# Mix phase: weight and gate splits shared between ScalarE and GpSimd, with the projection tiles, PSUM units and vector work put in a new order

A Trainium2 kernel in raw Bass, reviewed for correctness before it was run.

## The reference

~~~python
import jax, jax.numpy as jnp
from jax import lax
import numpy as np
D_MODEL = 1024
BATCH = 1
SEQ = 1024
DEPTH = 1
N_META = 16
D_MIX = D_MODEL
LRU_WIDTH = D_MIX // 2
LRU_HEADS = 8
LRU_HEAD_DIM = LRU_WIDTH // LRU_HEADS
LRU_CONV = 4
LRU_C = 8.0
MLA_HEADS = 8
QK_NOPE = 64
QK_ROPE = 32
QK_DIM = QK_NOPE + QK_ROPE
V_DIM = (D_MIX - LRU_WIDTH) // MLA_HEADS
Q_LORA = 256
KV_LORA = 128
ROPE_THETA = 10000.0
Q_BLOCK = 128
D_FF = 2816
FFN_CONV = 3
EPS = 1e-6
NEG_INF = -1e30
IN_COLS = 2 * LRU_WIDTH + Q_LORA + KV_LORA + QK_ROPE
kernel_name = "hymba_rglru_mla_convglu_encoder"
def rmsnorm(x, g):
    xf = x.astype(jnp.float32)
    y = xf * lax.rsqrt(jnp.mean(xf * xf, axis=-1, keepdims=True) + EPS)
    return (y * g.astype(jnp.float32)).astype(x.dtype)
def dwconv(x, w, b, left):
    K = w.shape[0]
    T = x.shape[1]
    xp = jnp.pad(x, ((0, 0), (left, K - 1 - left), (0, 0)))
    y = xp[:, 0:T] * w[0]
    for k in range(1, K):
        y = y + xp[:, k:k + T] * w[k]
    return y + b
def rope(x, pos):
    R = x.shape[-1]
    inv_freq = ROPE_THETA ** (-jnp.arange(0, R, 2, dtype=jnp.float32) / R)
    ang = pos[:, None] * inv_freq[None, :]
    cos = jnp.cos(ang)[:, None, :]
    sin = jnp.sin(ang)[:, None, :]
    xf = x.astype(jnp.float32)
    x1, x2 = xf[..., :R // 2], xf[..., R // 2:]
    out = jnp.concatenate([x1 * cos - x2 * sin, x1 * sin + x2 * cos], axis=-1)
    return out.astype(x.dtype)
def _lin_combine(left, right):
    a1, b1 = left
    a2, b2 = right
    return a1 * a2, a2 * b1 + b2
def rg_lru_bidir(xc, w_a, b_a, w_x, b_x, lam):
    B, T, W = xc.shape
    xf = xc.astype(jnp.float32)
    xh = xf.reshape(B, T, LRU_HEADS, LRU_HEAD_DIM)
    r = jax.nn.sigmoid(jnp.einsum('bthi,nhij->nbthj', xh, w_a.astype(jnp.float32)).reshape(2, B, T, W)
                       + b_a.astype(jnp.float32)[:, None, None, :])
    i = jax.nn.sigmoid(jnp.einsum('bthi,nhij->nbthj', xh, w_x.astype(jnp.float32)).reshape(2, B, T, W)
                       + b_x.astype(jnp.float32)[:, None, None, :])
    log_a = -LRU_C * r * jax.nn.softplus(-lam.astype(jnp.float32))[:, None, None, :]
    a = jnp.exp(log_a)
    u = jnp.sqrt(-jnp.expm1(2.0 * log_a)) * (i * xf[None])
    _, h_fwd = lax.associative_scan(_lin_combine, (a[0], u[0]), axis=1)
    _, h_bwd = lax.associative_scan(_lin_combine, (a[1], u[1]), axis=1, reverse=True)
    return (h_fwd + h_bwd).astype(xc.dtype)
def block_attention(q, k, v):
    B, T, H, Dk = q.shape
    n_blocks = -(-T // Q_BLOCK)
    T_pad = n_blocks * Q_BLOCK
    pad = ((0, 0), (0, T_pad - T), (0, 0), (0, 0))
    q, k, v = jnp.pad(q, pad), jnp.pad(k, pad), jnp.pad(v, pad)
    key_valid = jnp.arange(T_pad) < T
    scale = 1.0 / np.sqrt(Dk).astype(np.float32)
    qb = q.reshape(B, n_blocks, Q_BLOCK, H, Dk).transpose(1, 0, 2, 3, 4)
    def one_block(qblk):
        s = jnp.einsum('bqhd,bkhd->bhqk', qblk, k).astype(jnp.float32) * scale
        s = jnp.where(key_valid[None, None, None, :], s, NEG_INF)
        p = jax.nn.softmax(s, axis=-1).astype(v.dtype)
        return jnp.einsum('bhqk,bkhd->bqhd', p, v)
    o = lax.map(one_block, qb)
    o = o.transpose(1, 0, 2, 3, 4).reshape(B, T_pad, H, v.shape[-1])
    return o[:, :T]
def setup_inputs(seed: int = 0) -> dict:
    key = jax.random.key(seed)
    ks = jax.random.split(key, 32)
    f32 = jnp.float32
    def nrm(k, shape, fan_in):
        return jax.random.normal(k, shape, f32) * (fan_in ** -0.5)
    def gain(k, shape):
        return 1.0 + 0.02 * jax.random.normal(k, shape, f32)
    L = DEPTH
    a0 = jax.random.uniform(ks[10], (L, 2, LRU_WIDTH), f32, 0.9, 0.999)
    return {
        "x": jax.random.normal(ks[0], (BATCH, SEQ, D_MODEL), f32),
        "meta_tokens": jax.random.normal(ks[1], (N_META, D_MODEL), f32),
        "norm_mix_g": gain(ks[2], (L, D_MODEL)),
        "w_in": nrm(ks[3], (L, D_MODEL, IN_COLS), D_MODEL),
        "conv_lru_w": nrm(ks[4], (L, LRU_CONV, LRU_WIDTH), LRU_CONV),
        "conv_lru_b": 0.01 * jax.random.normal(ks[5], (L, LRU_WIDTH), f32),
        "lru_w_a": nrm(ks[6], (L, 2, LRU_HEADS, LRU_HEAD_DIM, LRU_HEAD_DIM), LRU_HEAD_DIM),
        "lru_b_a": 0.1 * jax.random.normal(ks[7], (L, 2, LRU_WIDTH), f32),
        "lru_w_x": nrm(ks[8], (L, 2, LRU_HEADS, LRU_HEAD_DIM, LRU_HEAD_DIM), LRU_HEAD_DIM),
        "lru_b_x": 0.1 * jax.random.normal(ks[9], (L, 2, LRU_WIDTH), f32),
        "lru_lambda": jnp.log(a0) - jnp.log1p(-a0),
        "lru_gate_g": gain(ks[11], (L, LRU_WIDTH)),
        "q_latent_g": gain(ks[12], (L, Q_LORA)),
        "w_uq": nrm(ks[13], (L, Q_LORA, MLA_HEADS * QK_DIM), Q_LORA),
        "kv_latent_g": gain(ks[14], (L, KV_LORA)),
        "w_ukv": nrm(ks[15], (L, KV_LORA, MLA_HEADS * (QK_NOPE + V_DIM)), KV_LORA),
        "q_norm_g": gain(ks[16], (L, QK_DIM)),
        "k_norm_g": gain(ks[17], (L, QK_DIM)),
        "mla_out_g": gain(ks[18], (L, MLA_HEADS * V_DIM)),
        "w_out": nrm(ks[19], (L, D_MIX, D_MODEL), D_MIX),
        "norm_ffn_g": gain(ks[20], (L, D_MODEL)),
        "w_ffn_up": nrm(ks[21], (L, D_MODEL, 2 * D_FF), D_MODEL),
        "conv_ffn_w": nrm(ks[22], (L, FFN_CONV, D_FF), FFN_CONV),
        "conv_ffn_b": 0.01 * jax.random.normal(ks[23], (L, D_FF), f32),
        "w_ffn_down": nrm(ks[24], (L, D_FF, D_MODEL), D_FF),
    }
def reference(x, meta_tokens, norm_mix_g, w_in, conv_lru_w, conv_lru_b, lru_w_a, lru_b_a,
              lru_w_x, lru_b_x, lru_lambda, lru_gate_g, q_latent_g, w_uq, kv_latent_g, w_ukv,
              q_norm_g, k_norm_g, mla_out_g, w_out, norm_ffn_g, w_ffn_up, conv_ffn_w,
              conv_ffn_b, w_ffn_down):
    B = x.shape[0]
    meta = jnp.broadcast_to(meta_tokens.astype(x.dtype)[None], (B, N_META, D_MODEL))
    h = jnp.concatenate([meta, x], axis=1)
    T = h.shape[1]
    pos = jnp.arange(T, dtype=jnp.float32)
    splits = np.cumsum([LRU_WIDTH, LRU_WIDTH, Q_LORA, KV_LORA]).tolist()
    for l in range(DEPTH):
        hn = rmsnorm(h, norm_mix_g[l])
        proj = hn @ w_in[l]
        x_lru, g_lru, c_q, c_kv, k_pe = jnp.split(proj, splits, axis=-1)
        xc = dwconv(x_lru, conv_lru_w[l], conv_lru_b[l], left=LRU_CONV // 2)
        y_lru = rg_lru_bidir(xc, lru_w_a[l], lru_b_a[l], lru_w_x[l], lru_b_x[l], lru_lambda[l])
        y_lru = y_lru * jax.nn.gelu(g_lru)
        q = (rmsnorm(c_q, q_latent_g[l]) @ w_uq[l]).reshape(B, T, MLA_HEADS, QK_DIM)
        kv = (rmsnorm(c_kv, kv_latent_g[l]) @ w_ukv[l]).reshape(B, T, MLA_HEADS, QK_NOPE + V_DIM)
        k_nope, v = kv[..., :QK_NOPE], kv[..., QK_NOPE:]
        k_rope = jnp.broadcast_to(k_pe[:, :, None, :], (B, T, MLA_HEADS, QK_ROPE))
        k = jnp.concatenate([k_nope, k_rope], axis=-1)
        q = rmsnorm(q, q_norm_g[l])
        k = rmsnorm(k, k_norm_g[l])
        q = jnp.concatenate([q[..., :QK_NOPE], rope(q[..., QK_NOPE:], pos)], axis=-1)
        k = jnp.concatenate([k[..., :QK_NOPE], rope(k[..., QK_NOPE:], pos)], axis=-1)
        y_mla = block_attention(q, k, v).reshape(B, T, MLA_HEADS * V_DIM)
        y = jnp.concatenate([rmsnorm(y_lru, lru_gate_g[l]), rmsnorm(y_mla, mla_out_g[l])], axis=-1)
        h = h + y @ w_out[l]
        hn = rmsnorm(h, norm_ffn_g[l])
        gate, up = jnp.split(hn @ w_ffn_up[l], 2, axis=-1)
        gate = dwconv(gate, conv_ffn_w[l], conv_ffn_b[l], left=FFN_CONV // 2)
        h = h + (jax.nn.silu(gate) * up) @ w_ffn_down[l]
    return h[:, N_META:]
_drawn_inputs = setup_inputs
def setup_inputs(seed=0):
    import zlib
    import numpy as np
    out = dict(_drawn_inputs(seed))
    spreads = {}
    factors = {'lru_b_a': 4.846,
     'lru_b_x': 3.138,
     'lru_gate_g': 5.191,
     'q_latent_g': 5.53,
     'kv_latent_g': 3.043,
     'q_norm_g': 5.045,
     'k_norm_g': 5.48,
     'mla_out_g': 5.512,
     'norm_ffn_g': 5.176,
     'conv_ffn_b': 8.0}
    for name, (base, spread) in spreads.items():
        noise = np.random.default_rng([zlib.crc32(name.encode()), seed]).standard_normal(out[name].shape)
        drawn = base * np.exp(spread * noise) if base else spread * noise
        out[name] = __import__('jax').numpy.asarray(drawn.astype(out[name].dtype))
    for name, factor in factors.items():
        out[name] = (out[name] * factor).astype(out[name].dtype)
    return out
~~~

## The kernel before

This version passed the check below.

Parts that the change does not touch are left out, as marked.

~~~python
from contextlib import ExitStack
import numpy as np
import concourse.bass as bass
from concourse import mybir
F32 = mybir.dt.float32
F32R = mybir.dt.float32r
ACT = mybir.ActivationFunctionType
ALU = mybir.AluOpType
AX = mybir.AxisListType
P = 128
D = 1024
KD = D // P
META = 16
SEQ = 1024
T = META + SEQ
XT = SEQ // P
NT = XT + 1
LRU = 512
LF = LRU // P
TAPS = 4
LRU_C = 8.0
HEADS = 8
NOPE, ROPE = 64, 32
QK = NOPE + ROPE
VD = 64
QL, KVL = 256, 128
FF = 2816
NFF = FF // P
EPS = 1e-6
CH = [(0, 348), (348, 346), (694, 346)]
WORD = 4
def token_rows(i):
    return (P, META + P * i) if i < XT else (META, 0)
COLS = {}
# ... lines 35 to 39 left out
NCOL = _at
class Place:
    BASE = 16512
# ... lines 43 to 55 left out
def chain(eng, sem):
# ... lines 57 to 61 left out
    return link
def split_products(nc, out, w_h, w_l, x_h, x_l, first, last):
    nc.tensor.matmul(out, w_h, x_h, start=first, stop=False)
    nc.tensor.matmul(out, w_h, x_l, start=False, stop=False)
    return nc.tensor.matmul(out, w_l, x_h, start=False, stop=last)
M_SMALL = 0
M_YL = 1400
M_A = M_YL + LF * T
# ... lines 70 to 81 left out
def mix_phase(nc, place, con, yl, cq, kpe_fm, psum, dram, sem):
# ... lines 83 to 96 left out
    A = [place(f"lru_a{d}", at + T * d, (T,)) for d in range(2)]
    W = [place(f"lru_w{d}", at + T * (2 + d), (T,)) for d in range(2)]
    X = [place(f"lru_x{d}", at + T * (4 + d), (T,)) for d in range(2)]
    S = [place(f"lru_s{d}", at + T * (6 + d), (T,)) for d in range(2)]
    xt = [place(f"xt{b}", at + T * b, (T,)) for b in range(4)]
    sq = [place(f"xsq{b}", at + T * (4 + b), (T,)) for b in range(2)]
    acc = place("xacc", at + T * 6, (T,)); at += 8 * T
    assert at <= M_CQ, (at, M_CQ)
    gw_raw = place("gw_raw", M_YL, (4 * LF, P))
    par = con["par"]
    def col(name, i):
        return par[:, COLS[name] + i:COLS[name] + i + 1]
    tiles = [("x", 0), ("x", 1), ("g", 0), ("g", 1), ("x", 2), ("g", 2), ("x", 3), ("g", 3),
             ("c", 0), ("c", 1), ("c", 2), ("k", 0)]
    first_col = {"x": 0, "g": LRU, "c": 2 * LRU, "k": 2 * LRU + QL + KVL}
    order = [("x", 0), ("x", 1), ("s", 0), ("g", 0), ("G", 0), ("g", 1), ("G", 1), ("x", 2), ("g", 2), ("G", 2),
             ("x", 3), ("g", 3), ("G", 3), ("c", 0), ("c", 1), ("c", 2), ("k", 0)]
    units = []
    for kind, f in order:
        if kind == "G":
            units += [(kind, f, d, w, c) for d in range(2) for w in range(2) for c in range(3)]
        else:
            units += [(kind, f, c) for c in range(3)]
    at_unit = {u: n for n, u in enumerate(units)}
    dve_reads = [("s", 0, 0), ("s", 0, 1), ("x", 0, 0), ("x", 0, 1), ("s", 0, 2), ("x", 0, 2)]
    dve_reads += [u for u in units if u[0] != "G" and u not in dve_reads]
    act_reads = [u for u in units if u[0] == "G"]
    def bank(u):
        return psum[at_unit[u] % 8]
    def wait_unit(eng, u):
        eng.wait_ge(sem["unit_done"], at_unit[u] + 1)
    def wait_bank(eng, u):
        n = at_unit[u] - 8
        if n >= 0:
            v = units[n]
            if v[0] == "G":
                eng.wait_ge(sem["unit_read_act"], act_reads.index(v) + 1)
            else:
                eng.wait_ge(sem["unit_read_dve"], dve_reads.index(v) + 1)
    def wait_tile(eng, n):
        kind, f = tiles[n]
        eng.wait_ge(sem["unit_done"], at_unit[(kind, f, 2)] + 1)
    with nc.Block() as block:
        @block.sync
        def _(sp):
            sp.dma_start(par, dram["par"]).then_inc(sem["par_in"], 16)
            def load_x(k):
                if k >= 4:
# ... lines 145 to 147 left out
            def load_w(n):
                if n >= 2:
                    sp.wait_ge(sem["w_split"], n - 1)
                cols = ROPE if tiles[n][0] == "k" else P
                c0 = first_col[tiles[n][0]] + P * tiles[n][1]
                sp.dma_start(w_raw[n % 2][:, :, 0:cols],
                             dram["w_in"].rearrange("(k p) n -> p k n", p=P)[:, :, c0:c0 + cols])\
                  .then_inc(sem["w_in"][n % 2], 16)
            load_x(0)
            load_w(0)
            load_x(1)
            load_w(1)
            for k in range(2, KD):
                load_x(k)
            sp.dma_start(gw_raw, dram["gate_w"]).then_inc(sem["gw_in"], 16)
            for n, name in enumerate(["ident", "gqk", "rope_c", "rope_s"]):
                sp.dma_start(con[name], dram[name]).then_inc(sem["con_in"], 16)
            for n in range(2, len(tiles)):
                load_w(n)
        @block.gpsimd
        def _(pool):
            link = chain(pool, sem["pool_link"])
            nc.gpsimd.memset(con["ones"], 1.0).then_inc(sem["ones"], 1)
            nc.gpsimd.memset(xpad[:, 0:2], 0.0).then_inc(sem["pads"], 1)
            nc.gpsimd.memset(xpad[:, T + 2:T + 3], 0.0).then_inc(sem["pads"], 1)
            def split_w(n):
                cols = ROPE if tiles[n][0] == "k" else P
                pool.wait_ge(sem["w_in"][n % 2], 16 * (n // 2 + 1))
                if n >= 2:
                    wait_tile(pool, n - 2)
                raw = w_raw[n % 2][:, :, 0:cols]
                link(nc.gpsimd.tensor_copy(w_h[n % 2][:, :, 0:cols], raw))
                nc.gpsimd.tensor_tensor(w_l[n % 2][:, :, 0:cols], raw, f32(w_h[n % 2][:, :, 0:cols]),
                                        ALU.subtract).then_inc(sem["w_split"], 1)
            def split_gates():
                pool.wait_ge(sem["gw_in"], 16)
                link(nc.gpsimd.tensor_copy(gw_h, gw_raw))
                nc.gpsimd.tensor_tensor(gw_l, gw_raw, f32(gw_h), ALU.subtract).then_inc(sem["gw_split"], 1)
            def low_xc(f):
                pool.wait_ge(sem["xc_hi"], f + 1)
                nc.gpsimd.tensor_tensor(xc_l, xc[f % 2], f32(xc_h), ALU.subtract).then_inc(sem["xc_lo"], 1)
            def square_a(f):
                if f:
                    pool.wait_ge(sem["y_lru"], f)
                for d in range(2):
                    pool.wait_ge(sem["a_ready"], 2 * f + d + 1)
                    nc.gpsimd.tensor_tensor(S[d], A[d], A[d], ALU.mult).then_inc(sem["a_sq"], 1)
            def join(f):
                pool.wait_ge(sem["scanned"], 2 * f + 2)
                link(nc.gpsimd.tensor_tensor(S[0], S[0], S[1], ALU.add))
                pool.wait_ge(sem["gelu"], f + 1)
                if f == 0:
                    pool.wait_ge(sem["gw_split"], 1)
                nc.gpsimd.tensor_tensor(yl[:, f, :], S[0], gel[f % 2], ALU.mult).then_inc(sem["y_lru"], 1)
            split_w(0)
            split_w(1)
            split_gates()
            split_w(2)
            low_xc(0)
            split_w(3)
            square_a(0)
            low_xc(1)
            for f in range(LF):
                if f < LF:
                    split_w(4 + 2 * f)
                    split_w(5 + 2 * f)
                join(f)
                if f + 1 < LF:
                    square_a(f + 1)
                if f + 2 < LF:
                    low_xc(f + 2)
        @block.scalar
        def _(act):
            link = chain(act, sem["act_link"])
            act.wait_ge(sem["par_in"], 16)
            for k in range(KD):
                act.wait_ge(sem["xt_in"][k % 4], 16 * (k // 4 + 1))
                nc.scalar.activation(xn_h[:, k, :], xt[k % 4], ACT.Copy, scale=col("mix_g", k)).then_inc(sem["x_hi"], 1)
                if k >= 2:
                    act.wait_ge(sem["x_acc"], k - 1)
                nc.scalar.activation(sq[k % 2], xt[k % 4], ACT.Square).then_inc(sem["x_sq"], 1)
            lam = par[:, COLS["lam"]:COLS["lam"] + 2 * LF]
            link(nc.scalar.activation(con["lam_t"][:, 0, :], lam, ACT.Abs))
            nc.scalar.activation(con["lam_t"][:, 1, :], con["lam_t"][:, 0, :], ACT.Exp, scale=-1.0).then_inc(sem["lam_e"], 1)
            for c, (c0, cn) in enumerate(CH):
                act.wait_ge(sem["unit_read_dve"], dve_reads.index(("s", 0, c)) + 1)
                nc.scalar.activation(rb[:, c0:c0 + cn], rb[:, c0:c0 + cn], ACT.Sqrt).then_inc(sem["std"], 1)
            for f in range(LF):
                act.wait_ge(sem["conv"], f + 1)
                if f:
                    act.wait_ge(sem["unit_done"], at_unit[("G", f - 1, 1, 1, 2)] + 1)
                nc.scalar.activation(xc_h, xc[f % 2], ACT.Copy).then_inc(sem["xc_hi"], 1)
                act.wait_ge(sem["unit_read_dve"], dve_reads.index(("g", f, 2)) + 1)
                nc.scalar.activation(gel[f % 2], gel[f % 2], ACT.Gelu_apprx_tanh).then_inc(sem["gelu"], 1)
                if f == 0:
                    act.wait_ge(sem["lam_done"], 1)
                for d in range(2):
                    if f:
                        act.wait_ge(sem["scanned"], 2 * (f - 1) + d + 1)
                    for w, out in ((0, A[d]), (1, X[d])):
                        hb = con["hb"][:, 4 * f + 2 * d + w:4 * f + 2 * d + w + 1]
                        for c, (c0, cn) in enumerate(CH):
                            wait_unit(act, ("G", f, d, w, c))
                            nc.scalar.activation(out[:, c0:c0 + cn], bank(("G", f, d, w, c))[:, 0:cn], ACT.Tanh,
                                                 bias=hb, scale=0.5).then_inc(sem["unit_read_act"], 1)
                    act.wait_ge(sem["unit_read_act"], 12 * f + 6 * d + 6)
                    p4 = con["sp4"][:, 2 * f + d:2 * f + d + 1]
                    n4 = con["sp4n"][:, 2 * f + d:2 * f + d + 1]
                    link(nc.scalar.activation(W[d], A[d], ACT.Tanh, bias=p4, scale=p4))
                    nc.scalar.activation(A[d], A[d], ACT.Exp, bias=n4, scale=n4).then_inc(sem["a_ready"], 1)
                for d in range(2):
                    act.wait_ge(sem["var_lru"], 2 * f + d + 1)
                    nc.scalar.activation(W[d], W[d], ACT.Sqrt).then_inc(sem["sqrt_lru"], 1)
        @block.vector
        def _(dve):
            link = chain(dve, sem["dve_link"])
            dve.wait_ge(sem["par_in"], 16)
            for k in range(KD):
                dve.wait_ge(sem["x_hi"], k + 1)
                nc.vector.scalar_tensor_tensor(out=xn_l[:, k, :], in0=xt[k % 4], scalar=col("mix_g", k),
                                               in1=f32(xn_h[:, k, :]), op0=ALU.mult, op1=ALU.subtract)\
                  .then_inc(sem["x_lo"], 1)
                dve.wait_ge(sem["x_sq"], k + 1)
                if k == 0:
                    nc.vector.tensor_copy(acc, sq[0]).then_inc(sem["x_acc"], 1)
                else:
                    dve.wait_ge(sem["x_acc"], k)
                    nc.vector.tensor_tensor(acc, acc, sq[k % 2], ALU.add).then_inc(sem["x_acc"], 1)
            link(nc.vector.tensor_scalar(con["hb"], par[:, COLS["gate_b"]:COLS["gate_b"] + 4 * LF], 0.5, None, ALU.mult))
            lt = con["lam_t"]
            z, e, w, w2, s, m = (lt[:, i, :] for i in (0, 1, 2, 3, 4, 5))
            dve.wait_ge(sem["lam_e"], 1)
            lam = par[:, COLS["lam"]:COLS["lam"] + 2 * LF]
            link(nc.vector.tensor_scalar(m, lam, -1.0, 0.0, ALU.mult, ALU.max))
            link(nc.vector.tensor_scalar(w2, e, 2.0, None, ALU.add))
            link(nc.vector.reciprocal(w, w2))
            link(nc.vector.tensor_tensor(w, w, e, ALU.mult))
            link(nc.vector.tensor_tensor(w2, w, w, ALU.mult))
            n_terms = 10
            link(nc.vector.tensor_scalar(s, w2, 1.0 / (2 * n_terms + 1), 1.0 / (2 * n_terms - 1), ALU.mult, ALU.add))
            for j in range(n_terms - 2, -1, -1):
                link(nc.vector.tensor_tensor(s, s, w2, ALU.mult))
                link(nc.vector.tensor_scalar(s, s, 1.0 / (2 * j + 1), None, ALU.add))
            link(nc.vector.tensor_tensor(s, s, w, ALU.mult))
            link(nc.vector.scalar_tensor_tensor(out=s, in0=s, scalar=2.0, in1=m, op0=ALU.mult, op1=ALU.add))
            link(nc.vector.tensor_scalar(con["sp4"], s, LRU_C / 2, None, ALU.mult))
            nc.vector.tensor_scalar(con["sp4n"], s, -LRU_C / 2, None, ALU.mult).then_inc(sem["lam_done"], 1)
            def variance(c):
                c0, cn = CH[c]
                wait_unit(dve, ("s", 0, c))
                nc.vector.tensor_scalar(rb[:, c0:c0 + cn], bank(("s", 0, c))[:, 0:cn], 1.0 / D, EPS,
                                        ALU.mult, ALU.add).then_inc(sem["unit_read_dve"], 1)
            def scale_rows(c):
                c0, cn = CH[c]
                dve.wait_ge(sem["std"], c + 1)
                link(nc.vector.reciprocal(rb[:, c0:c0 + cn], rb[:, c0:c0 + cn]))
            def read(u, out, m=P):
                c0, cn = CH[u[-1]]
                wait_unit(dve, u)
                nc.vector.tensor_tensor(out[:, c0:c0 + cn], bank(u)[0:m, 0:cn], rb[0:m, c0:c0 + cn], ALU.mult)\
                  .then_inc(sem["unit_read_dve"], 1)
            def done_reading(u):
                dve.wait_ge(sem["unit_read_dve"], dve_reads.index(u) + 1)
            def conv(f):
                done_reading(("x", f, 2))
                if f >= 2:
# ... lines 314 to 316 left out
                for k in range(1, TAPS):
                    ins = nc.vector.scalar_tensor_tensor(out=xc[f % 2], in0=xpad[:, k:k + T], scalar=taps[k],
                                                         in1=xc[f % 2], op0=ALU.mult, op1=ALU.add)
                    if k < TAPS - 1:
                        link(ins)
                ins.then_inc(sem["conv"], 1)
                dve.wait_ge(sem["conv"], f + 1)
            def read_gate(f):
                if f >= 2:
# ... lines 326 to 328 left out
            def recurrence(f):
                for d in range(2):
                    dve.wait_ge(sem["a_sq"], 2 * f + d + 1)
                    nc.vector.scalar_tensor_tensor(out=W[d], in0=S[d], scalar=1.0, in1=W[d], op0=ALU.add, op1=ALU.mult)\
                      .then_inc(sem["var_lru"], 1)
                    link(nc.vector.scalar_tensor_tensor(out=X[d], in0=X[d], scalar=1.0, in1=xc[f % 2],
                                                        op0=ALU.add, op1=ALU.mult))
                for d in range(2):
                    dve.wait_ge(sem["sqrt_lru"], 2 * f + d + 1)
                    link(nc.vector.scalar_tensor_tensor(out=X[d], in0=W[d], scalar=0.5, in1=X[d],
                                                        op0=ALU.mult, op1=ALU.mult))
# ... lines 340 to 346 left out
            scale_rows(0)
            dve.wait_ge(sem["pads"], 2)
            read(("x", 0, 0), xpad[:, 2:])
            scale_rows(1)
            read(("x", 0, 1), xpad[:, 2:])
            variance(2)
            scale_rows(2)
            read(("x", 0, 2), xpad[:, 2:])
            conv(0)
            for f in range(LF):
                if f < LF - 1 and f != 1:
                    pass
                if f == 0:
                    for c in range(3):
                        read(("x", 1, c), xpad[:, 2:])
                    conv(1)
                if f >= 2:
                    for c in range(3):
                        read(("x", f, c), xpad[:, 2:])
                    conv(f)
                read_gate(f)
                recurrence(f)
            for n in range(3):
                for c in range(3):
                    read(("c", n, c), cq[:, n, :])
            for c in range(3):
                read(("k", 0, c), kpe_fm[0], ROPE)
        @block.tensor
        def _(pe):
            def project(kinds, n0):
                for n, _ in enumerate(kinds):
                    pe.wait_ge(sem["w_split"], n0 + n + 1)
                us = [(kind, f, c) for kind, f in kinds for c in range(3)]
                for u in us:
                    wait_bank(pe, u)
                for k in range(KD):
                    if n0 == 0:
                        pe.wait_ge(sem["x_lo"], k + 1)
                    for u in us:
                        n = tiles.index(u[:2])
                        m = ROPE if u[0] == "k" else P
                        c0, cn = CH[u[2]]
                        ins = split_products(nc, bank(u)[0:m, 0:cn], w_h[n % 2][:, k, 0:m], w_l[n % 2][:, k, 0:m],
                                             xn_h[:, k, c0:c0 + cn], xn_l[:, k, c0:c0 + cn], k == 0, k == KD - 1)
                        if k == KD - 1:
                            ins.then_inc(sem["unit_done"], 1)
            for kind, f in order:
                if kind == "x" and f == 1:
                    continue
                if kind == "x" and f == 0:
                    project([("x", 0), ("x", 1)], 0)
                elif kind == "s":
                    pe.wait_ge(sem["ones"], 1)
                    pe.wait_ge(sem["x_acc"], KD)
                    for c, (c0, cn) in enumerate(CH):
                        wait_bank(pe, ("s", 0, c))
                        nc.tensor.matmul(bank(("s", 0, c))[:, 0:cn], con["ones"], acc[:, c0:c0 + cn],
                                         start=True, stop=True).then_inc(sem["unit_done"], 1)
                elif kind == "G":
                    pe.wait_ge(sem["gw_split"], 1)
                    pe.wait_ge(sem["xc_lo"], f + 1)
                    for u in units:
                        if u[:2] != ("G", f):
                            continue
                        _, _, d, w, c = u
                        c0, cn = CH[c]
                        m = 4 * f + 2 * d + w
                        wait_bank(pe, u)
                        split_products(nc, bank(u)[:, 0:cn], gw_h[:, m, :], gw_l[:, m, :], xc_h[:, c0:c0 + cn],
                                       xc_l[:, c0:c0 + cn], True, True).then_inc(sem["unit_done"], 1)
                else:
                    project([(kind, f)], tiles.index((kind, f)))
M_KPE = 53208 - (T + 8)
M_CQ = M_KPE - 3 * T
M_UQ = M_CQ - 2 * HEADS * QK - HEADS * (NOPE + VD)
M_QK = M_A
M_V = M_QK + NT * 2 * HEADS * QK
M_2 = M_V + NT * HEADS * 2 * VD
def qkv_phase(nc, place, con, cq, kpe_fm, qk, v, bank, dram, sem):
# ... lines 426 to 428 left out
    NQ, NKV = HEADS * QK, HEADS * (NOPE + VD)
# ... lines 430 to 452 left out
    ST = 48
# ... lines 454 to 461 left out
    PARTS = [(P, slice(0, XT)), (META, slice(XT, NT))]
    with nc.Block() as block:
# ... lines 464 to 468 left out
        def _(pool):
            nc.gpsimd.tensor_tensor(csq[:, 2, :], cq[:, 2, :], cq[:, 2, :], ALU.mult).then_inc(sem["csq"], 1)
            pool.wait_ge(sem["uq_hi"], 1)
            nc.gpsimd.tensor_tensor(uq_l, uq_raw, f32(uq_h), ALU.subtract).then_inc(sem["uq_lo"], 1)
            g = con["gqk"][:, :, NOPE:QK].unsqueeze(1).broadcast_to((P, NT, 2, ROPE))
            cs = con["rope_c"].unsqueeze(2).broadcast_to((P, NT, 2, ROPE))
# ... lines 475 to 504 left out
        def _(act):
            nc.scalar.activation(csq[:, 0, :], cq[:, 0, :], ACT.Square).then_inc(sem["csq_act"], 1)
            for k in range(3):
                g = par[:, COLS["q_g"] + k:COLS["q_g"] + k + 1]
                nc.scalar.activation(c_h[:, k, :], cq[:, k, :], ACT.Copy, scale=g).then_inc(sem["c_hi"], 1)
                if k == 1:
                    act.wait_ge(sem["uq_in"], 16)
                    nc.scalar.activation(uq_h, uq_raw, ACT.Copy).then_inc(sem["uq_hi"], 1)
            act.wait_ge(sem["kv_var"], 2)
            for n, ts in PARTS:
                nc.scalar.activation(r_kv[0:n, ts], r_kv[0:n, ts], ACT.Sqrt).then_inc(sem["kv_std"], 1)
            act.wait_ge(sem["st_mm"], 1)
            for n, ts in PARTS:
                nc.scalar.activation(psq[0:n, ts], st_ps[0:n, ts, 16:16 + ROPE], ACT.Square).then_inc(sem["pe_sq"], 1)
            def head_std(i):
                n, _ = token_rows(i)
# ... lines 521 to 523 left out
            for i in range(NT):
# ... lines 525 to 538 left out
                nc.scalar.activation(qsq[0:n].rearrange("p h d -> p (h d)"), q_sb[i % 2][0:n], ACT.Square)\
                  .then_inc(sem["squares"], 1)
                act.wait_ge(sem["kv_mm"], i + 1)
                if i == 0:
# ... lines 543 to 548 left out
                act.wait_ge(sem["kvs"], i + 1)
                nc.scalar.activation(ksq[0:n], kvs[i % 2][0:n, :, 0:NOPE], ACT.Square).then_inc(sem["squares"], 1)
                vt = v[0:n, i, :].rearrange("p (h d) -> p h d", h=HEADS)
                nc.scalar.activation(vt[:, :, 0:VD], kvs[i % 2][0:n, :, NOPE:], ACT.Copy).then_inc(sem["v_hi"], 1)
            head_std(NT - 1)
        @block.vector
        def _(dve):
            link = chain(dve, sem["dve_link2"])
            nc.vector.tensor_tensor(csq[:, 1, :], cq[:, 1, :], cq[:, 1, :], ALU.mult).then_inc(sem["csq_dve"], 1)
            dve.wait_ge(sem["ukv_in"], 16)
            link(nc.vector.tensor_copy(ukv_h, ukv_raw))
            nc.vector.tensor_tensor(ukv_l, ukv_raw, f32(ukv_h), ALU.subtract).then_inc(sem["ukv_lo"], 1)
            for k in range(3):
                g = par[:, COLS["q_g"] + k:COLS["q_g"] + k + 1]
                dve.wait_ge(sem["c_hi"], k + 1)
                nc.vector.scalar_tensor_tensor(out=c_l[:, k, :], in0=cq[:, k, :], scalar=g, in1=f32(c_h[:, k, :]),
                                               op0=ALU.mult, op1=ALU.subtract).then_inc(sem["c_lo"], 1)
            dve.wait_ge(sem["st_mm"], 1)
            for n, ts in PARTS:
# ... lines 568 to 572 left out
            for n, ts in PARTS:
                nc.vector.reciprocal(r_kv[0:n, ts], r_kv[0:n, ts]).then_inc(sem["kv_rstd"], 1)
            dve.wait_ge(sem["pe_sq"], 2)
            for n, ts in PARTS:
# ... lines 577 to 601 left out
            for i in range(NT + 2):
                if i < NT:
                    n, _ = token_rows(i)
                    st = stat[0:n, i % 2]
                    dve.wait_ge(sem["squares"], 2 * i + 1)
                    nc.vector.tensor_reduce(st[:, 16:24], qsq[0:n], AX.X, ALU.add).then_inc(sem["summed"], 1)
                if 1 <= i <= NT:
                    scale_q(i - 1)
                if i < NT:
                    dve.wait_ge(sem["squares"], 2 * i + 2)
                    nc.vector.tensor_reduce(st[:, 24:32], ksq[0:n], AX.X, ALU.add).then_inc(sem["summed"], 1)
                    dve.wait_ge(sem["summed"], 2 * i + 2)
# ... lines 614 to 655 left out
M_YM = 53208 - (KD // 2) * (SEQ + 2) - 8
M_YM -= M_YM % 8
SLOTS = NT
def attention_phase(nc, place, con, qk, v, ym, bank, dram, sem):
# ... lines 660 to 672 left out
    NX = 2 * HEADS
# ... lines 674 to 680 left out
    SCALE = float(np.float32(1.0) / np.sqrt(np.float32(QK)))
# ... lines 682 to 687 left out
    PREPARE = {0: ("tq0", "tq1", "", "tk0"), 1: ("", "tk1", "", "a0"), 2: ("a1", "", "a2", ""), 3: ("a3", "a4", "a5", "tm"),
               4: ("", "a6", "", "a7"), 5: ("a8", "a9", "a10", ""), 6: ("a11", "a12", "a13", ""),
               7: ("a14", "a15", "am", "r"), 8: ("", "", "", "")}
    CURRENT = {0: ("", "", "x0", ""), 1: ("x1", "", "x2", "")}
    FINISH = {2: ("", "l", "", "rt"), 4: ("b0", "", "b1", "")}
    META_QUERIES = {5: ("xt", "", "", ""), 7: ("", "", "", "xo")}
    NONE = ("", "", "", "")
# ... lines 695 to 707 left out
    BY_ACT = {"r", "x0", "x1", "x2"}
    HIGH = {"tq0": 1, "tq1": 1, "tk0": 1, "tk1": 1, "tm": 2, "rt": 1, "xt": 1, "xo": 1}
# ... lines 710 to 731 left out
    G = HEADS * SLOTS
    def summed(g):
        return XT * (g // SLOTS) + max(g % SLOTS, 1)
    with nc.Block() as block:
# ... lines 736 to 785 left out
        def _(act):
            def job(j):
# ... lines 788 to 808 left out
                elif kind == "r":
                    if h:
                        act.wait_ge(sem["row_in"], 16 * h)
                    nc.scalar.activation(r_row, side[0:XT, 0:P], ACT.Copy, scale=-1.0).then_inc(sem["side_read_act"], 1)
                    return
                elif kind[0] == "x":
# ... lines 815 to 825 left out
            for h, s in steps:
                g = SLOTS * h + s
                if h >= 1 and s == 2:
                    act.wait_ge(sem["pv_done"], SLOTS * h)
                    if h >= 2:
                        act.wait_ge(sem["o_sum"], h - 1)
                    nc.scalar.activation(o_lo[half_of(h - 1)], o_ps[VD:P], ACT.Copy).then_inc(sem["o_low"], 1)
                js = side_jobs(h, s)
                for j in js[0:2]:
# ... lines 835 to 853 left out
        def _(dve):
# ... lines 855 to 905 left out
            for h, s in steps:
# ... lines 907 to 913 left out
                def low_half(c):
                    cs = slice(512 * c, 512 * c + 512)
                    nc.vector.tensor_tensor(e_l[(g - 1) % 2][0:n, cs], e_f[(g - 1) % 3][0:n, cs],
                                            f32(e_h[(g - 1) % 3][0:n, cs]), ALU.subtract).then_inc(sem["e_lo"], 1)
                if js[0]:
                    job(js[0])
# ... lines 920 to 936 left out
                if h == HEADS - 1 and s == 4:
                    dve.wait_ge(sem["x_exp"], 1)
                    link(nc.vector.tensor_reduce(x_v[0:NX, 3, 1:2], x_row, AX.X, ALU.add))
                    link(nc.vector.reciprocal(x_v[0:NX, 3, 2:3], x_v[0:NX, 3, 1:2]))
                    nc.vector.tensor_scalar(x_row, x_row, x_v[0:NX, 3, 2:3], None, ALU.mult).then_inc(sem["x_prob"], 1)
        @block.tensor
        def _(pe):
# ... lines 944 to 1060 left out
M_H = M_A
M_HN = M_H + XT * D
M_HNL = M_HN + KD * Q2
M_3 = M_HNL + KD * Q2
def out_phase(nc, place, con, yl, ym, h, hn_h, hn_l, bank, dram, sem):
    half = D // 2
    at = M_3
# ... lines 1068 to 1085 left out
    def rows(i):
        return P if i < XT else 2
    def cols(i):
        return slice(2 + P * i, 2 + P * i + P) if i < XT else slice(0, 2)
    def yl_cols(i):
# ... lines 1091 to 1096 left out
    with nc.Block() as block:
# ... lines 1098 to 1112 left out
        def _(pool):
            for u, (c, i) in enumerate(units):
                n = rows(i)
                pool.wait_ge(sem["y_hi"], 2 * u + 1)
                nc.gpsimd.tensor_tensor(y_l[u % 2][:, 0:LF, 0:n], yl[:, :, yl_cols(i)], f32(y_h[u % 2][:, 0:LF, 0:n]),
                                        ALU.subtract).then_inc(sem["y_lo"], 1)
                pool.wait_ge(sem["y_hi"], 2 * u + 2)
                nc.gpsimd.tensor_tensor(y_l[u % 2][:, LF:, 0:n], ym[:, :, ym_cols(i)], f32(y_h[u % 2][:, LF:, 0:n]),
                                        ALU.subtract).then_inc(sem["y_lo"], 1)
        @block.scalar
        def _(act):
            def split_y(u):
                c, i = units[u]
                n = rows(i)
                if u >= 2:
                    act.wait_ge(sem["wo_mm"], u - 1)
                nc.scalar.activation(y_h[u % 2][:, 0:LF, 0:n], yl[:, :, yl_cols(i)], ACT.Copy).then_inc(sem["y_hi"], 1)
                nc.scalar.activation(y_h[u % 2][:, LF:, 0:n], ym[:, :, ym_cols(i)], ACT.Copy).then_inc(sem["y_hi"], 1)
            def split_w(m):
                k = m % KD
                act.wait_ge(sem["wo_in"][m % 4], 16 * (m // 4 + 1))
                g = par[:, COLS["out_g"] + k:COLS["out_g"] + k + 1]
                nc.scalar.activation(wo_h[m // KD][:, k, :], raw[m % 4], ACT.Copy, scale=g).then_inc(sem["wo_hi"], 1)
            split_y(0)
            split_y(1)
# ... lines 1138 to 1184 left out
        def _(dve):
            link = chain(dve, sem["dve_link4"])
            def split_w(m):
                k = m % KD
                g = par[:, COLS["out_g"] + k:COLS["out_g"] + k + 1]
# ... lines 1190 to 1236 left out
            def low_h(t):
# ... lines 1238 to 1240 left out
                nc.vector.tensor_tensor(hn_l[:, :, cols(i)], side.rearrange("p (k n) -> p k n", k=KD)[:, :, 0:n],
                                        f32(hn_h[:, :, cols(i)]), ALU.subtract).then_inc(sem["hn_lo"], 1)
            for u in range(2 * NT):
                add_groups(u)
# ... lines 1245 to 1288 left out
def ffn_phase(nc, place, con, h, hn_h, hn_l, bank, dram, out, sem):
# ... lines 1290 to 1308 left out
    GROUPS = NFF // 2
    NU = 2 * XT
# ... lines 1311 to 1317 left out
    with nc.Block() as block:
        @block.sync
        def _(sp):
            def load(g, wait=True):
                for e in range(2):
                    t = 2 * g + e
# ... lines 1324 to 1341 left out
        def _(pool):
            def low_up(t, e, first=False):
                pool.wait_ge(sem["up_hi"], t + 1)
                nc.gpsimd.tensor_tensor(up_l[e], up_raw, f32(up_h[e]), ALU.subtract).then_inc(sem["up_lo"], 1)
            def low_dn(t, e):
                pool.wait_ge(sem["dn_hi"], t + 1)
                nc.gpsimd.tensor_tensor(dn_l[e], dn_raw[e], f32(dn_h[e]), ALU.subtract).then_inc(sem["dn_lo"], 1)
            low_up(0, 0)
            low_up(1, 1)
            def group(g, more=True):
                for e in range(2):
                    low_dn(2 * g + e, e)
# ... lines 1354 to 1357 left out
        def _(act):
            def high_up(t, e):
                act.wait_ge(sem["up_in"], 16 * t + 16)
                nc.scalar.activation(up_h[e], up_raw, ACT.Copy).then_inc(sem["up_hi"], 1)
            high_up(0, 0)
            high_up(1, 1)
            def group(g, down=True, more=True):
                for e in range(2):
                    t = 2 * g + e
# ... lines 1367 to 1374 left out
                    if down:
                        act.wait_ge(sem["dn_mm"], NU * g)
                    nc.scalar.activation(a_h[e], pr, ACT.Copy).then_inc(sem["a_hi"], 1)
                    act.wait_ge(sem["dn_in"][e], 16 * g + 16)
                    nc.scalar.activation(dn_h[e], dn_raw[e], ACT.Copy).then_inc(sem["dn_hi"], 1)
                    if more:
                        act.wait_ge(sem["up_mm"], t + 1)
# ... lines 1382 to 1384 left out
        def _(dve):
            link = chain(dve, sem["dve_link5"])
            link(nc.vector.memset(gs[:, Q2:Q2 + 2], 0.0))
            def col(name, i):
                return par[:, bass.ds(COLS[name] + i, 1)]
            def group(g, down=True):
                for e in range(2):
                    t = 2 * g + e
# ... lines 1393 to 1410 left out
                    dve.wait_ge(sem["a_hi"], t + 1)
                    nc.vector.tensor_tensor(a_l[e], pr, f32(a_h[e]), ALU.subtract).then_inc(sem["a_lo"], 1)
            def add_down(g):
                for u in range(NU):
# ... lines 1415 to 1418 left out
                    dve.wait_ge(sem["dn_mm"], NU * g + u + 1)
                    nc.vector.tensor_tensor(r, bank(5 + u % 3), r, ALU.add).then_inc(sem["dn_read"], 1)
            over_groups(dve, lambda g: group(g, down=False), group, group)
            add_down(GROUPS - 1)
# ... lines 1423 to 1457 left out
                up(g, 0, False)
                down(g - 1)
                up(g, 1, False)
            def first(g):
                up(g, 0, True)
                up(g, 1, False)
            over_groups(pe, first, group, group)
            down(GROUPS - 1)
SEMS = """par_in gw_in con_in x_hi x_sq x_lo x_acc ones pads w_split gw_split xc_hi xc_lo a_ready a_sq scanned gelu y_lru
lam_e lam_done var std conv gate_in unit_done unit_read_act unit_read_dve var_lru sqrt_lru pool_link act_link dve_link
uq_in ukv_in csq uq_hi ukv_hi uq_lo v_hi v_lo gained roped c_hi c_lo kv_var kv_std kv_rstd q_mm kv_mm st_mm squares
summed kvs k_scaled q_scaled head_var head_std dve_link2 tables csq_act csq_dve pe_sq ukv_lo q_read k_nope rope_done
sel_in b_set e_summed e_full e_hi e_lo es_lo es_hi side_done side_hi side_read_act side_read_dve s_done pv_done o_low
o_sum y_mla xo_mm xo_low x_lo2 x_y x_exp q_low_meta dve_link3 o_hi x_max x_row_in x_in row_in x_prob
wo_lo wo_hi res_in y_hi y_lo ysq ysum y_var y_std yss_mm wo_mm h_done h_sq h_var h_std hn hn_t hn_hi hn_lo dve_link4
up_in up_hi up_lo dn_hi dn_lo gate_mm up_mm gate_read conv_a conv2 silu prod a_hi a_lo dn_mm dn_read stored
dve_link5""".split()
def build(nc, dram, out):
    with ExitStack() as ctx:
        place = Place(nc)
        con = constants(place)
        sem = {n: ctx.enter_context(nc.semaphore(n)) for n in SEMS}
        sem["xt_in"] = [ctx.enter_context(nc.semaphore(f"xt_in{b}")) for b in range(4)]
        sem["wo_in"] = [ctx.enter_context(nc.semaphore(f"wo_in{b}")) for b in range(4)]
        sem["dn_in"] = [ctx.enter_context(nc.semaphore(f"dn_in{b}")) for b in range(2)]
        sem["w_in"] = [ctx.enter_context(nc.semaphore(f"w_in{b}")) for b in range(2)]
        all_banks = ctx.enter_context(nc.psum_tensor("banks", [P, 8 * 512], F32))
        def bank(b, n=1):
            return all_banks[:, 512 * b:512 * (b + n)]
        yl = place("y_lru", M_YL, (LF, T))
# ... lines 1488 to 1501 left out
def _pack(inputs):
    a = {k: np.ascontiguousarray(np.asarray(v)) for k, v in inputs.items()}
    h0 = np.concatenate([a["meta_tokens"], a["x"][0]], axis=0)
    def cols(v):
        v = v.reshape(-1, v.shape[-1] // P, P)
        return v.transpose(1, 0, 2).reshape(-1, P).T
# ... lines 1508 to 1551 left out
def kernel(**inputs):
# ... lines 1553 to 1556 left out
    for name, a in _pack(inputs).items():
        arrays[f"in_{name}"] = a
        dram[name] = nc.dram_tensor(f"in_{name}", a.shape, mybir.dt.from_np(a.dtype), kind="ExternalInput").ap()
    out = nc.dram_tensor("out_0", (SEQ, D), F32, kind="ExternalOutput").ap()
# ... lines 1561 to 1564 left out
~~~

## The change

The change takes load off GpSimd in the mix phase. ScalarE now rounds the high halves of the projection and gate weights, and GpSimd only subtracts to get the low halves, with `w_hi` and `gw_hi` handing over between them. Two latent-projection tiles (`c` 0 and 1) move into the first two recurrence rounds so that TensorE and VectorE have work while the gates are processed. The first two sum-of-squares matmuls are issued before the last contraction step of the first projection, so the row scales are ready sooner, and the softplus arithmetic leaves VectorE's path to the first convolution.

~~~diff
--- before.py
+++ after.py
@@ -105,14 +105,14 @@
     gw_raw = place("gw_raw", M_YL, (4 * LF, P))
     par = con["par"]
     def col(name, i):
         return par[:, COLS[name] + i:COLS[name] + i + 1]
-    tiles = [("x", 0), ("x", 1), ("g", 0), ("g", 1), ("x", 2), ("g", 2), ("x", 3), ("g", 3),
-             ("c", 0), ("c", 1), ("c", 2), ("k", 0)]
+    tiles = [("x", 0), ("x", 1), ("g", 0), ("c", 0), ("g", 1), ("c", 1), ("x", 2), ("g", 2), ("x", 3), ("g", 3),
+             ("c", 2), ("k", 0)]
     first_col = {"x": 0, "g": LRU, "c": 2 * LRU, "k": 2 * LRU + QL + KVL}
-    order = [("x", 0), ("x", 1), ("s", 0), ("g", 0), ("G", 0), ("g", 1), ("G", 1), ("x", 2), ("g", 2), ("G", 2),
-             ("x", 3), ("g", 3), ("G", 3), ("c", 0), ("c", 1), ("c", 2), ("k", 0)]
-    units = []
+    order = [("g", 0), ("c", 0), ("G", 0), ("g", 1), ("c", 1), ("G", 1), ("x", 2), ("g", 2), ("G", 2),
+             ("x", 3), ("g", 3), ("G", 3), ("c", 2), ("k", 0)]
+    units = [("s", 0, 0), ("s", 0, 1)] + [("x", f, c) for f in range(2) for c in range(3)] + [("s", 0, 2)]
     for kind, f in order:
         if kind == "G":
             units += [(kind, f, d, w, c) for d in range(2) for w in range(2) for c in range(3)]
         else:
@@ -169,75 +169,81 @@
             link = chain(pool, sem["pool_link"])
             nc.gpsimd.memset(con["ones"], 1.0).then_inc(sem["ones"], 1)
             nc.gpsimd.memset(xpad[:, 0:2], 0.0).then_inc(sem["pads"], 1)
             nc.gpsimd.memset(xpad[:, T + 2:T + 3], 0.0).then_inc(sem["pads"], 1)
-            def split_w(n):
+            def low_w(n):
                 cols = ROPE if tiles[n][0] == "k" else P
-                pool.wait_ge(sem["w_in"][n % 2], 16 * (n // 2 + 1))
-                if n >= 2:
-                    wait_tile(pool, n - 2)
-                raw = w_raw[n % 2][:, :, 0:cols]
-                link(nc.gpsimd.tensor_copy(w_h[n % 2][:, :, 0:cols], raw))
-                nc.gpsimd.tensor_tensor(w_l[n % 2][:, :, 0:cols], raw, f32(w_h[n % 2][:, :, 0:cols]),
-                                        ALU.subtract).then_inc(sem["w_split"], 1)
-            def split_gates():
-                pool.wait_ge(sem["gw_in"], 16)
-                link(nc.gpsimd.tensor_copy(gw_h, gw_raw))
-                nc.gpsimd.tensor_tensor(gw_l, gw_raw, f32(gw_h), ALU.subtract).then_inc(sem["gw_split"], 1)
+                pool.wait_ge(sem["w_hi"], n + 1)
+                nc.gpsimd.tensor_tensor(w_l[n % 2][:, :, 0:cols], w_raw[n % 2][:, :, 0:cols],
+                                        f32(w_h[n % 2][:, :, 0:cols]), ALU.subtract).then_inc(sem["w_split"], 1)
             def low_xc(f):
                 pool.wait_ge(sem["xc_hi"], f + 1)
                 nc.gpsimd.tensor_tensor(xc_l, xc[f % 2], f32(xc_h), ALU.subtract).then_inc(sem["xc_lo"], 1)
-            def square_a(f):
+            def square_a(f, d):
                 if f:
                     pool.wait_ge(sem["y_lru"], f)
-                for d in range(2):
-                    pool.wait_ge(sem["a_ready"], 2 * f + d + 1)
-                    nc.gpsimd.tensor_tensor(S[d], A[d], A[d], ALU.mult).then_inc(sem["a_sq"], 1)
+                pool.wait_ge(sem["a_ready"], 2 * f + d + 1)
+                nc.gpsimd.tensor_tensor(S[d], A[d], A[d], ALU.mult).then_inc(sem["a_sq"], 1)
             def join(f):
                 pool.wait_ge(sem["scanned"], 2 * f + 2)
                 link(nc.gpsimd.tensor_tensor(S[0], S[0], S[1], ALU.add))
                 pool.wait_ge(sem["gelu"], f + 1)
                 if f == 0:
                     pool.wait_ge(sem["gw_split"], 1)
                 nc.gpsimd.tensor_tensor(yl[:, f, :], S[0], gel[f % 2], ALU.mult).then_inc(sem["y_lru"], 1)
-            split_w(0)
-            split_w(1)
-            split_gates()
-            split_w(2)
-            low_xc(0)
-            split_w(3)
-            square_a(0)
-            low_xc(1)
+            low_w(0)
+            low_w(1)
+            pool.wait_ge(sem["gw_hi"], 1)
+            nc.gpsimd.tensor_tensor(gw_l, gw_raw, f32(gw_h), ALU.subtract).then_inc(sem["gw_split"], 1)
+            low_w(2)
+            low_w(3)
             for f in range(LF):
-                if f < LF:
-                    split_w(4 + 2 * f)
-                    split_w(5 + 2 * f)
+                if f:
+                    low_w(2 * f + 4)
+                low_xc(f)
+                if f == 0:
+                    low_w(4)
+                square_a(f, 0)
+                low_w(2 * f + 5)
+                square_a(f, 1)
                 join(f)
-                if f + 1 < LF:
-                    square_a(f + 1)
-                if f + 2 < LF:
-                    low_xc(f + 2)
         @block.scalar
         def _(act):
             link = chain(act, sem["act_link"])
             act.wait_ge(sem["par_in"], 16)
+            def high_w(n):
+                cols = ROPE if tiles[n][0] == "k" else P
+                act.wait_ge(sem["w_in"][n % 2], 16 * (n // 2 + 1))
+                if n >= 2:
+                    wait_tile(act, n - 2)
+                nc.scalar.activation(w_h[n % 2][:, :, 0:cols], w_raw[n % 2][:, :, 0:cols], ACT.Copy).then_inc(sem["w_hi"], 1)
             for k in range(KD):
                 act.wait_ge(sem["xt_in"][k % 4], 16 * (k // 4 + 1))
                 nc.scalar.activation(xn_h[:, k, :], xt[k % 4], ACT.Copy, scale=col("mix_g", k)).then_inc(sem["x_hi"], 1)
                 if k >= 2:
                     act.wait_ge(sem["x_acc"], k - 1)
                 nc.scalar.activation(sq[k % 2], xt[k % 4], ACT.Square).then_inc(sem["x_sq"], 1)
+                if k < 2:
+                    high_w(k)
             lam = par[:, COLS["lam"]:COLS["lam"] + 2 * LF]
             link(nc.scalar.activation(con["lam_t"][:, 0, :], lam, ACT.Abs))
             nc.scalar.activation(con["lam_t"][:, 1, :], con["lam_t"][:, 0, :], ACT.Exp, scale=-1.0).then_inc(sem["lam_e"], 1)
+            act.wait_ge(sem["gw_in"], 16)
+            nc.scalar.activation(gw_h, gw_raw, ACT.Copy).then_inc(sem["gw_hi"], 1)
             for c, (c0, cn) in enumerate(CH):
                 act.wait_ge(sem["unit_read_dve"], dve_reads.index(("s", 0, c)) + 1)
                 nc.scalar.activation(rb[:, c0:c0 + cn], rb[:, c0:c0 + cn], ACT.Sqrt).then_inc(sem["std"], 1)
+                if c >= 1:
+                    high_w(c + 1)
             for f in range(LF):
+                if f:
+                    high_w(2 * f + 4)
                 act.wait_ge(sem["conv"], f + 1)
                 if f:
                     act.wait_ge(sem["unit_done"], at_unit[("G", f - 1, 1, 1, 2)] + 1)
                 nc.scalar.activation(xc_h, xc[f % 2], ACT.Copy).then_inc(sem["xc_hi"], 1)
+                if f == 0:
+                    high_w(4)
                 act.wait_ge(sem["unit_read_dve"], dve_reads.index(("g", f, 2)) + 1)
                 nc.scalar.activation(gel[f % 2], gel[f % 2], ACT.Gelu_apprx_tanh).then_inc(sem["gelu"], 1)
                 if f == 0:
                     act.wait_ge(sem["lam_done"], 1)
@@ -254,8 +260,10 @@
                     p4 = con["sp4"][:, 2 * f + d:2 * f + d + 1]
                     n4 = con["sp4n"][:, 2 * f + d:2 * f + d + 1]
                     link(nc.scalar.activation(W[d], A[d], ACT.Tanh, bias=p4, scale=p4))
                     nc.scalar.activation(A[d], A[d], ACT.Exp, bias=n4, scale=n4).then_inc(sem["a_ready"], 1)
+                    if d == 0:
+                        high_w(2 * f + 5)
                 for d in range(2):
                     act.wait_ge(sem["var_lru"], 2 * f + d + 1)
                     nc.scalar.activation(W[d], W[d], ACT.Sqrt).then_inc(sem["sqrt_lru"], 1)
         @block.vector
@@ -272,27 +280,28 @@
                     nc.vector.tensor_copy(acc, sq[0]).then_inc(sem["x_acc"], 1)
                 else:
                     dve.wait_ge(sem["x_acc"], k)
                     nc.vector.tensor_tensor(acc, acc, sq[k % 2], ALU.add).then_inc(sem["x_acc"], 1)
-            link(nc.vector.tensor_scalar(con["hb"], par[:, COLS["gate_b"]:COLS["gate_b"] + 4 * LF], 0.5, None, ALU.mult))
-            lt = con["lam_t"]
-            z, e, w, w2, s, m = (lt[:, i, :] for i in (0, 1, 2, 3, 4, 5))
-            dve.wait_ge(sem["lam_e"], 1)
-            lam = par[:, COLS["lam"]:COLS["lam"] + 2 * LF]
-            link(nc.vector.tensor_scalar(m, lam, -1.0, 0.0, ALU.mult, ALU.max))
-            link(nc.vector.tensor_scalar(w2, e, 2.0, None, ALU.add))
-            link(nc.vector.reciprocal(w, w2))
-            link(nc.vector.tensor_tensor(w, w, e, ALU.mult))
-            link(nc.vector.tensor_tensor(w2, w, w, ALU.mult))
-            n_terms = 10
-            link(nc.vector.tensor_scalar(s, w2, 1.0 / (2 * n_terms + 1), 1.0 / (2 * n_terms - 1), ALU.mult, ALU.add))
-            for j in range(n_terms - 2, -1, -1):
-                link(nc.vector.tensor_tensor(s, s, w2, ALU.mult))
-                link(nc.vector.tensor_scalar(s, s, 1.0 / (2 * j + 1), None, ALU.add))
-            link(nc.vector.tensor_tensor(s, s, w, ALU.mult))
-            link(nc.vector.scalar_tensor_tensor(out=s, in0=s, scalar=2.0, in1=m, op0=ALU.mult, op1=ALU.add))
-            link(nc.vector.tensor_scalar(con["sp4"], s, LRU_C / 2, None, ALU.mult))
-            nc.vector.tensor_scalar(con["sp4n"], s, -LRU_C / 2, None, ALU.mult).then_inc(sem["lam_done"], 1)
+            def softplus():
+                link(nc.vector.tensor_scalar(con["hb"], par[:, COLS["gate_b"]:COLS["gate_b"] + 4 * LF], 0.5, None, ALU.mult))
+                lt = con["lam_t"]
+                z, e, w, w2, s, m = (lt[:, i, :] for i in (0, 1, 2, 3, 4, 5))
+                dve.wait_ge(sem["lam_e"], 1)
+                lam = par[:, COLS["lam"]:COLS["lam"] + 2 * LF]
+                link(nc.vector.tensor_scalar(m, lam, -1.0, 0.0, ALU.mult, ALU.max))
+                link(nc.vector.tensor_scalar(w2, e, 2.0, None, ALU.add))
+                link(nc.vector.reciprocal(w, w2))
+                link(nc.vector.tensor_tensor(w, w, e, ALU.mult))
+                link(nc.vector.tensor_tensor(w2, w, w, ALU.mult))
+                n_terms = 10
+                link(nc.vector.tensor_scalar(s, w2, 1.0 / (2 * n_terms + 1), 1.0 / (2 * n_terms - 1), ALU.mult, ALU.add))
+                for j in range(n_terms - 2, -1, -1):
+                    link(nc.vector.tensor_tensor(s, s, w2, ALU.mult))
+                    link(nc.vector.tensor_scalar(s, s, 1.0 / (2 * j + 1), None, ALU.add))
+                link(nc.vector.tensor_tensor(s, s, w, ALU.mult))
+                link(nc.vector.scalar_tensor_tensor(out=s, in0=s, scalar=2.0, in1=m, op0=ALU.mult, op1=ALU.add))
+                link(nc.vector.tensor_scalar(con["sp4"], s, LRU_C / 2, None, ALU.mult))
+                nc.vector.tensor_scalar(con["sp4n"], s, -LRU_C / 2, None, ALU.mult).then_inc(sem["lam_done"], 1)
             def variance(c):
                 c0, cn = CH[c]
                 wait_unit(dve, ("s", 0, c))
                 nc.vector.tensor_scalar(rb[:, c0:c0 + cn], bank(("s", 0, c))[:, 0:cn], 1.0 / D, EPS,
@@ -352,24 +361,24 @@
             variance(2)
             scale_rows(2)
             read(("x", 0, 2), xpad[:, 2:])
             conv(0)
+            for c in range(3):
+                read(("x", 1, c), xpad[:, 2:])
+            conv(1)
+            softplus()
             for f in range(LF):
-                if f < LF - 1 and f != 1:
-                    pass
-                if f == 0:
-                    for c in range(3):
-                        read(("x", 1, c), xpad[:, 2:])
-                    conv(1)
                 if f >= 2:
                     for c in range(3):
                         read(("x", f, c), xpad[:, 2:])
                     conv(f)
                 read_gate(f)
+                if f < 2:
+                    for c in range(3):
+                        read(("c", f, c), cq[:, f, :])
                 recurrence(f)
-            for n in range(3):
-                for c in range(3):
-                    read(("c", n, c), cq[:, n, :])
+            for c in range(3):
+                read(("c", 2, c), cq[:, 2, :])
             for c in range(3):
                 read(("k", 0, c), kpe_fm[0], ROPE)
         @block.tensor
         def _(pe):
@@ -381,29 +390,30 @@
                     wait_bank(pe, u)
                 for k in range(KD):
                     if n0 == 0:
                         pe.wait_ge(sem["x_lo"], k + 1)
+                        if k == KD - 1:
+                            squares(0)
+                            squares(1)
                     for u in us:
                         n = tiles.index(u[:2])
                         m = ROPE if u[0] == "k" else P
                         c0, cn = CH[u[2]]
                         ins = split_products(nc, bank(u)[0:m, 0:cn], w_h[n % 2][:, k, 0:m], w_l[n % 2][:, k, 0:m],
                                              xn_h[:, k, c0:c0 + cn], xn_l[:, k, c0:c0 + cn], k == 0, k == KD - 1)
                         if k == KD - 1:
                             ins.then_inc(sem["unit_done"], 1)
+            def squares(c):
+                pe.wait_ge(sem["ones"], 1)
+                pe.wait_ge(sem["x_acc"], KD)
+                wait_bank(pe, ("s", 0, c))
+                c0, cn = CH[c]
+                nc.tensor.matmul(bank(("s", 0, c))[:, 0:cn], con["ones"], acc[:, c0:c0 + cn],
+                                 start=True, stop=True).then_inc(sem["unit_done"], 1)
+            project([("x", 0), ("x", 1)], 0)
+            squares(2)
             for kind, f in order:
-                if kind == "x" and f == 1:
-                    continue
-                if kind == "x" and f == 0:
-                    project([("x", 0), ("x", 1)], 0)
-                elif kind == "s":
-                    pe.wait_ge(sem["ones"], 1)
-                    pe.wait_ge(sem["x_acc"], KD)
-                    for c, (c0, cn) in enumerate(CH):
-                        wait_bank(pe, ("s", 0, c))
-                        nc.tensor.matmul(bank(("s", 0, c))[:, 0:cn], con["ones"], acc[:, c0:c0 + cn],
-                                         start=True, stop=True).then_inc(sem["unit_done"], 1)
-                elif kind == "G":
+                if kind == "G":
                     pe.wait_ge(sem["gw_split"], 1)
                     pe.wait_ge(sem["xc_lo"], f + 1)
                     for u in units:
                         if u[:2] != ("G", f):
@@ -1463,9 +1473,9 @@
                 up(g, 1, False)
             over_groups(pe, first, group, group)
             down(GROUPS - 1)
 SEMS = """par_in gw_in con_in x_hi x_sq x_lo x_acc ones pads w_split gw_split xc_hi xc_lo a_ready a_sq scanned gelu y_lru
-lam_e lam_done var std conv gate_in unit_done unit_read_act unit_read_dve var_lru sqrt_lru pool_link act_link dve_link
+lam_e lam_done w_hi gw_hi var std conv gate_in unit_done unit_read_act unit_read_dve var_lru sqrt_lru pool_link act_link dve_link
 uq_in ukv_in csq uq_hi ukv_hi uq_lo v_hi v_lo gained roped c_hi c_lo kv_var kv_std kv_rstd q_mm kv_mm st_mm squares
 summed kvs k_scaled q_scaled head_var head_std dve_link2 tables csq_act csq_dve pe_sq ukv_lo q_read k_nope rope_done
 sel_in b_set e_summed e_full e_hi e_lo es_lo es_hi side_done side_hi side_read_act side_read_dve s_done pv_done o_low
 o_sum y_mla xo_mm xo_low x_lo2 x_y x_exp q_low_meta dve_link3 o_hi x_max x_row_in x_in row_in x_prob
~~~

## The check

The check is the build for the chip, then a run in the instruction-level simulator with its race detector on. The run must end, and the outputs must be finite and agree with the reference within bounds. The ways it can end:

A. it passes
B. a data race: two accesses to the same memory (SBUF, PSUM or DRAM) that nothing orders, a PSUM bank conflict among them
C. a semaphore race: a wait that different increments can meet, or an increment or clear that is not ordered with a wait and can change what the wait sees
D. deadlock or hang: instructions wait on each other for ever, whether the build finds the cycle, the simulator stops, or the run times out
E. NaN or inf turns up in an output or on the way
F. wrong values: finite, but they differ from the reference by more than the check allows
G. a read of memory that was never written or still holds another tile's data, or an access out of bounds
H. the build refuses the kernel: no space, an operand or instruction that the hardware rules do not allow, or a check of the builder such as low-precision accumulation
I. the chip stops the program with an error

## The review, before the run

**Unit order against `unit_done`.** The new `units` list gives s0, s1 = 0, 1; x0 = 2–4; x1 = 5–7; s2 = 8; g0 = 9–11; c0 = 12–14; G0 = 15–26; g1 = 27–29; c1 = 30–32; G1 = 33–44; and so on up to k0 = 84–86. TensorE calls `squares(0)` and `squares(1)` at `k == KD - 1`, before any x unit increments, and `squares(2)` after the project. Its increments therefore come in list order. The open x groups are in banks 2–7 and the two `start=True` square matmuls are in banks 0 and 1, so no accumulation is cleared.

**Read order against `unit_read_dve`.** VectorE reads s0, s1, x00, x01, s2, x02, x1, g0, c0, g1, c1, x2, g2, x3, g3, c2, k0. `dve_reads` lists exactly this, so each `index(...) + 1` names the right read. The opening `variance(0)` and `variance(1)` are in elided lines that are unchanged.

**Bank reuse.** s2 reuses bank 0 behind the read of s0. Units 12–14 wait for x02, x10 and x11. Units 17–22 wait for the g0 and c0 reads. VectorE makes those reads before `recurrence(0)`, so they do not depend on the gates. G1 units 38–40 wait for the c1 reads, which also precede `recurrence(1)`.

**Weight buffers.**
- `high_w` runs for 0, 1 in the x loop, 2, 3 in the sqrt loop, 4 and 5 in round 0, then 6/7, 8/9 and 10/11. `low_w` runs in the same order, 12 each.
- `w_h[n % 2]` is overwritten after `wait_tile(act, n - 2)`. TensorE's use of tile n-2 came after `w_split`, so GpSimd's read of the old `w_h` is covered too.
- `w_l` is covered through `pool.wait_ge(sem["w_hi"], n + 1)`.
- `load_w(n)` waits for `w_split >= n - 1`. That follows both ScalarE's and GpSimd's reads of `w_raw[n % 2]`, and it keeps the `w_in` counts ordered.

**Deadlock.**
- `high_w(2)` needs `unit_done >= 5` and `high_w(3)` needs 8. The first projection meets both without `xc_hi` or std(2).
- `high_w(4)` needs g0 done (12). That needs `w_split >= 3` and the reads of s1, x00 and x01, all earlier.
- `high_w(5)` stands between the two directions and needs only c0 (15). GpSimd's `low_w(5)` before `square_a(0, 1)` is therefore fed before ScalarE begins d = 1.
- `high_w(6)` needs g1 (30). Its banks are units 19–21, read in ScalarE's round 0.
- Rounds 2 and 3 repeat this with x2 and x3. `high_w(8)` needs x2 done, whose banks 37–39 were read in round 1.
- `softplus()` needs only the early `lam_e`, and `lam_done` is waited for after g0 is read.

**Gate weights.** `gw_raw` shares space with `yl`. ScalarE reads it before `gw_hi`, GpSimd before `gw_split`, and `join(0)` waits for `gw_split`.

**Shared scratch.** `acc` lies on `S[0]`. The late `squares(2)` is unit 8, while `square_a(0, 0)` follows `a_ready`, which follows unit 15 or later. `xt` and `sq` lie on A, W and X. Their readers feed `x_lo` and `x_acc`, which TensorE waits for before any gate unit.

**Recurrence scratch.** Each `square_a(f, d)` keeps the `y_lru` wait. `xc_h` still waits for the last gate unit of the previous round, and `low_xc(f)` is ordered through `xc_hi`.

**Numerics and build.** ScalarE already writes rounded halves with `ACT.Copy` for `xn_h`. The low half is a difference from the rounded value, so the split does not depend on which engine rounds. Shapes match the old copies. Both new semaphores are in `SEMS`, about 150 in all. `squares` is defined before `project` is called.

**Least trust.** `cq[:, 0, :]` and `cq[:, 1, :]` are now written in rounds 0 and 1, long before `xpad`, `xc` and `gel` retire. `assert at <= M_CQ` keeps the sequential buffers below `cq`, but some placements are elided. A rough total of the visible sizes is about 48 words above `M_CQ`, so at least one buffer must live elsewhere. If it lay in `cq`, the early writes would clash. `kpe_fm`, still written last, or spare `yl` space are likelier homes.

Chances: A 0.82, B 0.06, C 0.01, D 0.04, E 0.01, F 0.04, G 0.01, H 0.01, I 0.00.

Forecast: A

## The result

The version passed the check.

## Why

The change renumbers the mix phase, so many `unit_done` and `unit_read_dve` targets in it move at once. They stay right because `at_unit`, `bank` and all of `dve_reads` but its written-out, unchanged first six entries are computed from the lists, and the engine programs issue in the order of those lists.

**Square sums inside the first projection.** `units` begins `[("s", 0, 0), ("s", 0, 1)]`, then six x units, then `("s", 0, 2)`. TensorE calls `squares(0)` and `squares(1)` at `k == KD - 1`, before any x unit increments `unit_done`, and `squares(2)` after `project`. The six open x groups hold banks 2–7 and the squares hold 0 and 1, so their `start=True` touches no open sum. Had the list still put the x units first, the first square's increment would have reached x00's target while that group was still open. VectorE's reads of s0 and s1 stand before its read of x00, and their targets would have been 7 and 8, so VectorE would not have read x00 early, but the row scales would have lost their head start (not run).

**The early latent reads.** Units 20–22 of G0 reuse the banks of c0 (12–14) and wait for VectorE's reads. Those stand between `read_gate(f)` and `recurrence(f)`. ScalarE needs unit 20 before `a_ready` reaches 1. With the c0 reads placed after `recurrence(0)`:
- VectorE, still in `recurrence(0)`, waits for `a_sq`.
- GpSimd waits for `a_ready`.
- ScalarE waits for unit 20.
- TensorE waits for the c0 reads that VectorE has not reached.

That is a deadlock (not run). c1 has the same shape with units 38–40.

**`high_w(2 * f + 5)` between the directions.** In GpSimd's code `low_w(2 * f + 5)` precedes `square_a(f, 1)`. ScalarE issues the matching `high_w` under `if d == 0`, before it waits for `var_lru`. If ScalarE issued it after that loop, it would wait for the second `var_lru` of the round. VectorE gives that only after the second `a_sq`, and GpSimd would still be at `low_w` (not run).

**Weight buffers.** ScalarE overwrites `w_h[n % 2]` after `wait_tile(act, n - 2)`. TensorE reached that tile only after `w_split`, so GpSimd's read of the old `w_h` has ended too. GpSimd overwrites `w_l` after `pool.wait_ge(sem["w_hi"], n + 1)`, which carries the same fact. `sp.wait_ge(sem["w_split"], n - 1)` protects `w_raw` against both readers, since `low_w` follows `high_w` of the same tile.

**Gate weights.** `gw_raw` and `yl` start at the same place. ScalarE is a new reader of `gw_raw`; its read ends before `gw_hi`, GpSimd's before `gw_split`, and `join(0)` waits for `gw_split`.

**Shared scratch.** `acc` occupies `S[0]`. `squares(2)` reads it as unit 8, while `square_a(0, 0)` writes there only after ScalarE has read units 15–20.

**Numbers.** `w_l` is `w_raw` minus the value actually stored in `w_h`, so a different rounding on ScalarE is largely absorbed in the low half; the product of the two low halves is dropped, as before. The passing check agrees with this.

**Not settled.** Several buffer placements are left out, as are the lines after `if f >= 2:` in `conv` and `read_gate`. The pass shows that early `cq` writes did no detected harm in this run; it does not show where every buffer lies. No run here measures how the chance of trouble, or the time, depends on the new order.

## On a chip

The PSUM page of the Trainium skill says two engines on one bank and quadrant at once raise an error rather than stall, so on a chip the order rests on the same `unit_done` and read counts that the simulator exercised. How ScalarE's `ACT.Copy` rounds the weights on the chip, and whether the lighter GpSimd load saves time, no run shown settles.

## The review in hindsight

The forecast was right. What decided it was numbering all units with real values and following each bank wait to its reader, as in "VectorE makes those reads before `recurrence(0)`, so they do not depend on the gates", together with the check that `high_w(5)` "stands between the two directions". Those are two places where a small shift would have closed a cycle of waits.

One flaw is real. The review speaks of "a rough total of the visible sizes" that is "about 48 words above `M_CQ`", but the placements of `w_raw`, `xn_h`, `xpad`, `xc`, `gel` and others are among the lines left out, so most of those sizes were inferred from use, not visible. The total could not carry the conclusion that "at least one buffer must live elsewhere", though the review rightly kept the matter as a doubt, not as a ground for another letter.

The deadlock section states what `high_w` 2 to 6 and 8 wait for, but it does not say outright that moving the latent reads behind `recurrence(f)` would have hung the phase, which is the most useful fact about that edit.

## What to carry to other kernels

When work units are renumbered, write out the new index of each unit, the bank it takes and the reader it must wait for, and check that each engine issues and reads in exactly the listed order. When a step moves from one engine to another, place its new wait and its new increment in the code order of both engines and look for a cycle through the engines in between. Check again every buffer that gained a reader, and follow the chain of semaphores from that reader to the next writer.
